# A change to a kernel

A Trainium2 kernel in raw Bass for eight cores. Each change is traced through the code before it is run; then its result is given, and at the end why.

## The reference

~~~python
import jax, jax.numpy as jnp
from jax import lax
import numpy as np
D_MODEL = 4096
BATCH = 4
SEQ = 2048
DEPTH = 1
MIX_WIDTH = D_MODEL
HEAD_DIM = 128
CONV_WIDTH = MIX_WIDTH // 2
GMLP_WIDTH = MIX_WIDTH - CONV_WIDTH
CONV_GROUPS = CONV_WIDTH // HEAD_DIM
GMLP_HEADS = GMLP_WIDTH // HEAD_DIM
CONV_K = 3
CHUNK = 128
D_FF = 4 * D_MODEL
IN_PROJ_WIDTH = 3 * CONV_WIDTH + 2 * GMLP_WIDTH
EPS = 1e-5
kernel_name = "hybrid_shortconv_gmlp_block"
def rmsnorm(x, g):
    xf = x.astype(jnp.float32)
    inv = lax.rsqrt(jnp.mean(xf * xf, axis=-1, keepdims=True) + EPS)
    return (xf * inv * g.astype(jnp.float32)).astype(x.dtype)
def short_conv_mixer(b_gate, c_gate, h_in, conv_w):
    h = c_gate * h_in
    S = h.shape[1]
    hp = jnp.pad(h, ((0, 0), (CONV_K - 1, 0), (0, 0)))
    y = conv_w[0] * hp[:, 0:S]
    for k in range(1, CONV_K):
        y = y + conv_w[k] * hp[:, k:k + S]
    return b_gate * y
def chunked_spatial_gating(u, v, spatial_w, spatial_b):
    bsz, S, _ = v.shape
    n_chunks = S // CHUNK
    causal = jnp.tril(jnp.ones((CHUNK, CHUNK), dtype=bool))
    w = jnp.where(causal[None], spatial_w, jnp.zeros((), spatial_w.dtype))
    vc = v.reshape(bsz, n_chunks, CHUNK, GMLP_HEADS, HEAD_DIM)
    s = jnp.einsum('hts,bcshd->bcthd', w, vc) + spatial_b.T[None, None, :, :, None]
    return u * s.reshape(bsz, S, GMLP_WIDTH)
def setup_inputs(seed: int = 0) -> dict:
    key = jax.random.key(seed)
    ks = jax.random.split(key, 13)
    f32 = jnp.float32
    x = jax.random.normal(ks[0], (BATCH, SEQ, D_MODEL), f32)
    mix_norm_g = 1.0 + 0.02 * jax.random.normal(ks[1], (DEPTH, D_MODEL), f32)
    w_in = jax.random.normal(ks[2], (DEPTH, D_MODEL, IN_PROJ_WIDTH), f32) * D_MODEL ** -0.5
    conv_w = jax.random.normal(ks[3], (DEPTH, CONV_K, CONV_WIDTH), f32) * CONV_K ** -0.5
    spatial_w = jax.random.normal(ks[4], (DEPTH, GMLP_HEADS, CHUNK, CHUNK), f32) * (0.5 * CHUNK ** -0.5)
    spatial_b = 1.0 + 0.02 * jax.random.normal(ks[5], (DEPTH, GMLP_HEADS, CHUNK), f32)
    conv_out_norm_g = 1.0 + 0.02 * jax.random.normal(ks[6], (DEPTH, CONV_WIDTH), f32)
    gmlp_out_norm_g = 1.0 + 0.02 * jax.random.normal(ks[7], (DEPTH, GMLP_WIDTH), f32)
    w_out = jax.random.normal(ks[8], (DEPTH, MIX_WIDTH, D_MODEL), f32) * MIX_WIDTH ** -0.5
    mlp_norm_g = 1.0 + 0.02 * jax.random.normal(ks[9], (DEPTH, D_MODEL), f32)
    w_up = jax.random.normal(ks[10], (DEPTH, D_MODEL, D_FF), f32) * D_MODEL ** -0.5
    w_down = jax.random.normal(ks[11], (DEPTH, D_FF, D_MODEL), f32) * D_FF ** -0.5
    final_norm_g = 1.0 + 0.02 * jax.random.normal(ks[12], (D_MODEL,), f32)
    return {"x": x, "mix_norm_g": mix_norm_g, "w_in": w_in, "conv_w": conv_w,
            "spatial_w": spatial_w, "spatial_b": spatial_b,
            "conv_out_norm_g": conv_out_norm_g, "gmlp_out_norm_g": gmlp_out_norm_g,
            "w_out": w_out, "mlp_norm_g": mlp_norm_g, "w_up": w_up, "w_down": w_down,
            "final_norm_g": final_norm_g}
def reference(x, mix_norm_g, w_in, conv_w, spatial_w, spatial_b, conv_out_norm_g,
              gmlp_out_norm_g, w_out, mlp_norm_g, w_up, w_down, final_norm_g):
    split_points = [CONV_WIDTH, 2 * CONV_WIDTH, 3 * CONV_WIDTH, 3 * CONV_WIDTH + GMLP_WIDTH]
    h = x
    for l in range(DEPTH):
        xn = rmsnorm(h, mix_norm_g[l])
        proj = jnp.einsum('bsd,de->bse', xn, w_in[l])
        b_gate, c_gate, h_in, u, v = jnp.split(proj, split_points, axis=-1)
        y_a = short_conv_mixer(b_gate, c_gate, h_in, conv_w[l])
        y_b = chunked_spatial_gating(jax.nn.gelu(u), jax.nn.gelu(v),
                                     spatial_w[l], spatial_b[l])
        y = jnp.concatenate([rmsnorm(y_a, conv_out_norm_g[l]),
                             rmsnorm(y_b, gmlp_out_norm_g[l])], axis=-1)
        h = h + jnp.einsum('bse,ed->bsd', y, w_out[l])
        xn = rmsnorm(h, mlp_norm_g[l])
        a = jnp.square(jax.nn.relu(jnp.einsum('bsd,df->bsf', xn, w_up[l])))
        h = h + jnp.einsum('bsf,fd->bsd', a, w_down[l])
    return rmsnorm(h, final_norm_g)
~~~

## The kernel

This version passes the check below. Parts that the changes do not touch are left out, as marked.

~~~python
import numpy as np
from contextlib import ExitStack
import concourse.bass as bass
import concourse.mybir as mybir
from concourse.bass_utils import run_bass_kernel_spmd
F32 = mybir.dt.float32
BF16 = mybir.dt.bfloat16
AF = mybir.ActivationFunctionType
ALU = mybir.AluOpType
AXX = mybir.AxisListType.X
D = 4096
TOK = 1024
HT = 512
KC = 32
CW = 2048
DFF = 16384
EPS = 1e-5
NP = 16
NRS = 17
PSZ = 7
NPAR = 177
PL = {1: 0, 2: 1, 7: 2, 5: 3, 4: 4, 3: 5, 6: 6}
Q11, Q21, Q12, Q22 = 5, 6, 3, 4
STEPS = [(1, 0, "s0"), (4, 1, "s1"), (5, 2, "a1"), (7, 0, "s2"), (2, 1, "a0"), (3, 2, "s3"), (6, 0, "s4")]
SUMS = [("a0", "a1", 1), ("b0", "a0", -1), ("b0", "a1", 1), ("b1", "a1", -1), ("a0", "b1", 1)]
SUM_AT = {0: 0, 1: 1, 3: 2, 5: 3, 6: 4}
CB, CC, CH, CU, CV = 0, 16, 32, 48, 64
NCL = 4
def visit_list():
    v = []
    std = [(2 * j, 2 * j + 1) for j in range(NP)]
    for hp in range(8):
        v.append(("v", hp, std, CV + 2 * hp, CV + 2 * hp + 1))
        v.append(("u", hp, std, CU + 2 * hp, CU + 2 * hp + 1))
    for j in range(16):
        v.append(("ch", j, std, CC + j, CH + j))
        if j >= NCL and j % 2:
            v.append(("b", j - 1, std, CB + j - 1, CB + j))
    yp = [(16 + 2 * j, 17 + 2 * j) for j in range(8)] + [(2 * j, 2 * j + 1) for j in range(8)]
    for i in range(16):
        v.append(("out", i, yp, 2 * i, 2 * i + 1))
    for f in range(64):
        v.append(("up", f, std, 2 * f, 2 * f + 1))
    for s in range(64):
        ps = [(s + i) % 64 for i in range(NP)]
        n = s % 16
        v.append(("dn", s, [(2 * p, 2 * p + 1) for p in ps], 2 * n, 2 * n + 1))
    return v
WMAT = {"v": "in", "u": "in", "ch": "in", "b": "in", "out": "out", "up": "up", "dn": "dn"}
class Tok:
    __slots__ = ("sem", "val")
    def __init__(self, sem, val):
        self.sem = sem
        self.val = val
class Buf:
    regions = {}
    def __init__(self, name, region=None, lo=0, size=0):
        self.name = name
        self.region = region
        self.lo, self.hi = lo, lo + size
        self.w = None
        self.r = {}
        if region is not None:
            Buf.regions.setdefault(region, []).append(self)
    def over(self):
        if self.region is None:
            return [self]
        return [b for b in Buf.regions[self.region] if b.lo < self.hi and self.lo < b.hi]
class DmaSem:
    def __init__(self, sem):
        self.sem = sem
        self.val = 0
class Prog:
    def __init__(self, nc, es):
        Buf.regions = {}
        self.nc = nc
        self.q = {e: [] for e in ("pe", "act", "dve", "pool", "sp")}
        self.sems = {}
        for e in ("pe", "act", "dve", "pool"):
            self.sems[e] = es.enter_context(nc.semaphore("c_" + e))
        self.cnt = {e: 0 for e in self.sems}
        self.waited = {}
    def wait(self, eng, tok):
        if tok is None:
            return
        key = (eng, id(tok.sem))
        if self.waited.get(key, 0) >= tok.val:
            return
        self.waited[key] = tok.val
        sem, val = tok.sem, tok.val
        self.q[eng].append(lambda e: e.wait_ge(sem, val))
    def deps(self, eng, reads, writes):
        own = self.sems["pe"] if eng == "pe" else None
        for b in reads:
            self.wait(eng, b.w)
        for b in writes:
            for o in b.over():
                if o.w is not None and o.w.sem is not own:
                    self.wait(eng, o.w)
                for t in list(o.r.values()):
                    if t.sem is not own:
                        self.wait(eng, t)
    def commit(self, tok, reads, writes):
        for b in reads:
            old = b.r.get(id(tok.sem))
            if old is None or old.val < tok.val:
                b.r[id(tok.sem)] = tok
        for b in writes:
            b.w = tok
            b.r = {}
    def op(self, eng, fn, reads=(), writes=()):
        return self.group(eng, [fn], reads, writes)
    def group(self, eng, fns, reads=(), writes=(), cols=()):
        self.deps(eng, reads, writes)
        self.cnt[eng] += 1
        sem = self.sems[eng]
# ... lines 117 to 119 left out
        last = fns[-1]
        self.q[eng].append(lambda e: last(e).then_inc(sem, 1))
        self.commit(tok, reads, writes)
        for b in cols:
            b.w = tok
        return tok
    def pe(self, fns, reads=(), writes=()):
        return self.group("pe", fns, reads, writes)
    def act(self, fn, reads=(), writes=(), cols=()):
        return self.group("act", [fn], reads, writes, cols)
    def dve(self, fn, reads=(), writes=()):
        return self.group("dve", [fn], reads, writes)
    def dma(self, eng, dsem, fn, reads=(), writes=()):
        self.deps(eng, reads, writes)
        dsem.val += 16
        sem = dsem.sem
        tok = Tok(sem, dsem.val)
        self.q[eng].append(lambda e: fn(e).then_inc(sem, 16))
        self.commit(tok, reads, writes)
        return tok
def build_nc():
    nc = bass.Bass("TRN2", target_bir_lowering=False)
    dt_in = lambda n, s: nc.dram_tensor(n, s, F32, kind="ExternalInput").ap()
    V = visit_list()
    NV = len(V)
# ... lines 145 to 158 left out
    out = nc.dram_tensor("out", [KC, 128, TOK], F32, kind="ExternalOutput").ap()
    h_d = nc.dram_tensor("h_d", [KC, 128, TOK], F32).ap()
    y_d = nc.dram_tensor("y_d", [KC, 128, TOK], F32).ap()
    b0_d = nc.dram_tensor("b0_d", [NCL, 128, TOK], F32).ap()
    hp_d = nc.dram_tensor("hp_d", [NP, 128, PSZ * HT], BF16).ap()
    a_d = nc.dram_tensor("a_d", [DFF // 256, 128, PSZ * HT], BF16).ap()
    with ExitStack() as es:
        sb = lambda n, s, d: es.enter_context(nc.sbuf_tensor(n, s, d))
        P = Prog(nc, es)
        newsem = lambda n: DmaSem(es.enter_context(nc.semaphore(n)))
        R_BYTES = NRS * PSZ * HT * 2
        T_BYTES = 28672
        RR = sb("RR", [128, R_BYTES // 4], F32)
        WA = [sb("WA%d" % i, [128, 4096], BF16) for i in range(3)]
        WB = [sb("WB%d" % i, [128, 4096], BF16) for i in range(2)]
        SU = sb("SU", [128, 5 * 1024], F32)
        TT = sb("TT", [128, T_BYTES // 4], F32)
        pcol = sb("pcol", [128, NPAR], F32)
        pst = [es.enter_context(nc.psum_tensor("ps%d" % i, [128, 512], F32)) for i in range(8)]
        B_ps = [Buf("ps%d" % i) for i in range(8)]
        def view(t, reg, name, lo, n, dt=F32):
            sz = n * (4 if dt == F32 else 2)
            ap = t[:, lo // 4:(lo + sz + 3) // 4]
            if dt != F32:
                ap = ap.bitcast(dt)[:, 0:n]
            return ap, Buf(name, reg, lo, sz)
        def tv(name, lo, n, dt=F32):
            assert lo + n * (4 if dt == F32 else 2) <= T_BYTES, name
            return view(TT, "T", name, lo, n, dt)
        def th(name, lo):
            ap, _ = view(TT, "T", name, lo, TOK)
            return ap, [Buf("%s_%d" % (name, h), "T", lo + h * 2048, 2048) for h in range(2)]
        SLOT = PSZ * HT * 2
        R = RR[:].bitcast(BF16).rearrange("p (s c) -> p s c", c=PSZ * HT)
        B_R = [[Buf("R%d_%d" % (s, q), "R", s * SLOT + q * HT * 2, HT * 2) for q in range(PSZ)]
               for s in range(NRS)]
        def plane(s, q, n=1):
            return R[:, s, q * HT:(q + n) * HT]
        SPO = 16 * SLOT
        def spv(name, lo, n, dt=F32):
            assert lo + n * (4 if dt == F32 else 2) <= SLOT, name
            return view(RR, "R", name, SPO + lo, n, dt)
        B_WA = [Buf("WA%d" % i) for i in range(3)]
        B_WB = [Buf("WB%d" % i) for i in range(2)]
# ... lines 203 to 206 left out
        inv, B_inv = th("inv", 0)
        sqacc, B_sqa = th("sqacc", 4096)
        m1, B_m1 = tv("m1", 8192, HT)
        m4, B_m4 = tv("m4", 10240, HT)
# ... lines 211 to 231 left out
        B_hf = [Buf("hf0", "T", 16392, 2048), Buf("hf1", "T", 16392 + 2048, 2048)]
# ... lines 233 to 250 left out
        fin = [view(RR, "R", "fin%d" % i, i * 4096, TOK) for i in range(29)]
# ... lines 252 to 256 left out
        B_hp = [Buf("hp%d" % i) for i in range(NP)]
        B_ad = [Buf("a_d%d" % i) for i in range(DFF // 256)]
# ... lines 259 to 265 left out
        s_misc = {n: newsem("s_" + n) for n in ("spw", "par", "xh", "idt")}
        s_bias = [newsem("s_bias%d" % i) for i in range(2)]
        s_ys = [newsem("s_ys%d" % i) for i in range(4)]
# ... lines 269 to 272 left out
        s_st = [newsem("s_st%d" % i) for i in range(2)]
        s_R = [newsem("s_R%d" % i) for i in range(NRS)]
        s_fl = [newsem("s_fl%d" % i) for i in range(29)]
        s_o = [newsem("s_o%d" % i) for i in range(KC)]
        deferred = []
        def defer(n, fn):
            deferred.append([n, fn])
        def tick():
            for it in deferred:
                it[0] -= 1
            for it in [i for i in deferred if i[0] <= 0]:
                deferred.remove(it)
                it[1]()
        def flush():
            while deferred:
                tick()
        def tt(eng, o, a, b, op, reads, writes):
            return P.op(eng, lambda e: e.tensor_tensor(out=o, in0=a, in1=b, op=op), reads=reads, writes=writes)
        ADD, SUB, MUL, MAX = ALU.add, ALU.subtract, ALU.mult, ALU.max
        def act(o, i, func, reads, writes, **kw):
            P.act(lambda e: e.activation(out=o, in_=i, func=func, **kw), reads=reads, writes=writes)
        mb = {"n": 0}
        def misc_bank():
            i = 6 + mb["n"] % 2
            mb["n"] += 1
            return pst[i], B_ps[i]
        def mm1(bnk, lo, n, pairs, reads, bb, first=True, last=True):
            fns = []
            for i, (l, r) in enumerate(pairs):
                fns.append(lambda e, l=l, r=r, i=i: e.matmul(
                    bnk[:, lo:lo + n], lhsT=l, rhs=r, start=first and i == 0,
                    stop=last and i == len(pairs) - 1))
            P.pe(fns, reads=reads, writes=[bb])
        def col_sums(src, bsrc, h):
            bnk, bb = misc_bank()
            mm1(bnk, 0, HT, [(ones, src[:, h * HT:(h + 1) * HT])], [bsrc[h], B_const], bb)
            return bnk, bb
        def rms_row(src, bsrc, dst, bdst, width):
            for h in range(2):
                s = slice(h * HT, (h + 1) * HT)
                bnk, bb = col_sums(src, bsrc, h)
                act(dst[:, s], bnk[:], AF.Sqrt, [bb], [bdst[h]], scale=1.0 / width, bias=EPS)
                P.dve(lambda e, s=s: e.reciprocal(out=dst[:, s], in_=dst[:, s]), reads=[bdst[h]], writes=[bdst[h]])
        def zero(ap, bufs):
            P.dve(lambda e: e.memset(ap, 0.0), writes=bufs)
        def sq_add(src, bsrc, tq, dst, bdst, eng="pool"):
            q, bq = tq
            act(q, src, AF.Square, [bsrc], [bq])
            tt(eng, dst, dst, q, ADD, [bq, bdst], [bdst])
        def combos1(pl3, bp):
            a = pl3[:, 5 * HT:7 * HT].rearrange("p (k t) -> p k t", t=HT)
            P.dve(lambda e: e.tensor_tensor(
                out=pl3[:, 0:2 * HT].rearrange("p (k t) -> p k t", t=HT), in0=a,
                in1=pl3[:, 4 * HT:5 * HT].unsqueeze(1).to_broadcast([128, 2, HT]), op=ADD),
                reads=[bp[5], bp[6], bp[4]], writes=[bp[0], bp[1]])
        def combos2(pl3, bp):
            tt("dve", pl3[:, 2 * HT:3 * HT], pl3[:, 3 * HT:4 * HT], pl3[:, 4 * HT:5 * HT], SUB,
               [bp[3], bp[4]], [bp[2]])
            tt("dve", pl3[:, 6 * HT:7 * HT], pl3[:, 6 * HT:7 * HT], pl3[:, 5 * HT:6 * HT], SUB,
               [bp[6], bp[5]], [bp[6]])
            tt("dve", pl3[:, 3 * HT:4 * HT], pl3[:, 3 * HT:4 * HT], pl3[:, 5 * HT:6 * HT], ADD,
               [bp[3], bp[5]], [bp[3]])
        def wload(v, which):
            if v >= NV:
                return
            m, i = windex[v]
            if which == 0:
                s, t, b, sem = v % 3, WA, B_WA, s_WA
            else:
                s, t, b, sem = v % 2, WB, B_WB, s_WB
            n = len(V[v][2])
            P.dma("pool", sem[s], lambda e: e.dma_start(out=t[s][:, 0:n * 256], in_=w_st[m][i, which, :, 0:n * 256]),
                  writes=[b[s]])
        def piece(v, name):
            n = len(V[v][2])
            if name[0] == "s":
                a, b = su[int(name[1])]
                return a, b
            t, b = (WA[v % 3], B_WA[v % 3]) if name[0] == "a" else (WB[v % 2], B_WB[v % 2])
            h = int(name[1])
            return t[:, h * n * 128:(h + 1) * n * 128], b
        def wsum(v, i):
            if v >= NV:
                return
            n = len(V[v][2]) * 128
            x, y, sg = SUMS[i]
            (xa, xb), (ya, yb) = piece(v, x), piece(v, y)
            so, sob = su[i]
            tt("dve", so[:, 0:n], xa, ya, ADD if sg > 0 else SUB, [xb, yb], [sob])
        def run_visit(v, slots, cons, gsz=16, halo=None):
            n = len(V[v][2])
            bs = 3 * (v % 2)
            bk = [(pst[bs + i], B_ps[bs + i]) for i in range(3)]
            for st, (pr_, bi, src) in enumerate(STEPS):
                wt, bw = piece(v, src)
                bnk, bb = bk[bi]
                first = pr_ in (1, 4, 5, 6)
                last = pr_ in (7, 2, 3, 6)
                q = PL[pr_]
                for g0 in range(0, n, gsz):
                    g1_ = min(n, g0 + gsz)
                    fns = []
                    wr = [bb]
                    rd = [bw] + [B_R[slots[j]][q] for j in range(g0, g1_)]
                    for j in range(g0, g1_):
                        fns.append(lambda e, j=j, wt=wt, bnk=bnk, q=q, first=first, last=last: e.matmul(
                            bnk[:], lhsT=wt[:, j * 128:(j + 1) * 128], rhs=plane(slots[j], q),
                            start=first and j == 0, stop=last and j == n - 1, skip_group_check=True))
                        if halo is not None and pr_ in halo:
                            hsrc, hb, hfirst, hlast = halo[pr_]
                            fns.append(lambda e, j=j, wt=wt, hsrc=hsrc, hb=hb, hfirst=hfirst, hlast=hlast: e.matmul(
                                pst[hb][:, 0:2], lhsT=wt[:, j * 128:(j + 1) * 128], rhs=hsrc(j),
                                start=hfirst and j == 0, stop=hlast and j == n - 1, skip_group_check=True))
                    if halo is not None and pr_ in halo:
                        wr = wr + [B_ps[halo[pr_][1]]]
                        rd = rd + [B_xhb, B_hs]
                    P.pe(fns, reads=rd, writes=wr)
                if st == 0:
                    act(m1, bnk[:], AF.Copy, [bb], [B_m1])
                elif st == 1:
                    act(m4, bnk[:], AF.Copy, [bb], [B_m4])
                elif st == 2:
                    tt("dve", m4, m4, bnk[:], SUB, [bb, B_m4], [B_m4])
                    cons["d"]()
                elif st == 3:
                    cons["c11"](bnk, bb)
                elif st == 4:
                    cons["c21"](bnk, bb)
                    tt("dve", m1, m1, bnk[:], SUB, [bb, B_m1], [B_m1])
                    tt("dve", m1, m1, m4, ADD, [B_m4, B_m1], [B_m1])
                elif st == 5:
                    cons["c12"](bnk, bb)
                    tt("dve", m1, bnk[:], m1, ADD, [bb, B_m1], [B_m1])
                    cons["g"]()
                else:
                    cons["c22"](bnk, bb)
                if st in SUM_AT:
                    wsum(v + 1, SUM_AT[st])
                if st == 4:
                    wload(v + 3, 0)
                if st == 6:
                    wload(v + 3, 1)
                tick()
        nop = lambda: None
        P.dma("act", s_misc["par"], lambda e: e.dma_start(out=pcol[:], in_=par), writes=[B_const])
        B_pcol = B_const
        def xload(k):
            a, b = xst[k % 5]
            P.dma("sp", s_x[k % 5], lambda e: e.dma_start(out=a, in_=xT[k]), writes=[b])
# ... lines 422 to 430 left out
        def xq(k):
            return Q12 if k % 2 else Q11
# ... lines 433 to 447 left out
            def cmm(e, i, k=k, t=t):
                c0 = (k % 8) * 512 + (i // 2) * 128
                return e.matmul(pst[i][:], lhsT=t[:, c0:c0 + 128], rhs=plane(k // 2, xq(k) + i % 2),
                                start=k == 0, stop=k == KC - 1)
# ... lines 452 to 493 left out
        def x_norm():
# ... lines 495 to 511 left out
            for hd in range(2):
                bias_load(hd)
        def bias_load(hd):
            if hd < 16:
                P.dma("sp", s_bias[hd % 2], lambda e: e.dma_start(
                    out=biasb[hd % 2][0], in_=sp_b[hd].partition_broadcast(128)), writes=[biasb[hd % 2][1]])
        defer(1, x_norm)
        hsl = lambda h: slice(h * HT, (h + 1) * HT)
        un = {"n": 0}
        def scaled(dst, bdst, h, bnk, bb, extra):
            if extra is None:
                tt("dve", dst, bnk[:], inv[:, hsl(h)], MUL, [bb, B_inv[h]], [bdst])
            else:
                a, ba = extra
                tt("dve", dst, bnk[:], a, ADD, [bb, ba], [bdst])
                tt("dve", dst, dst, inv[:, hsl(h)], MUL, [bdst, B_inv[h]], [bdst])
        def v_unit(hd, h, bnk, bb, extra):
            g, bg = gu[un["n"] % 2]
            c, bc = gvc[un["n"] % 2]
            un["n"] += 1
            scaled(g, bg, h, bnk, bb, extra)
            act(c, g, AF.Gelu_apprx_tanh, [bg], [bc])
            def transp():
                tb_, tbb = misc_bank()
                fns = [lambda e, ck=ck: e.matmul(tb_[:, ck * 128:(ck + 1) * 128], lhsT=c[:, ck * 128:(ck + 1) * 128],
                                                 rhs=idt, start=True, stop=True) for ck in range(4)]
                P.pe(fns, reads=[bc, B_idt], writes=[tbb])
                o, bo = gvT[hd % 2]
                act(o[:, h * 4:h * 4 + 4, :], tb_[:].rearrange("p (c e) -> p c e", e=128), AF.Copy, [tbb], [bo])
            defer(1, transp)
        def u_unit(hd, h, bnk, bb, extra):
            g, bg = gu[un["n"] % 2]
            t_, bt = tb[un["n"] % 2]
            un["n"] += 1
            scaled(g, bg, h, bnk, bb, extra)
            act(g, g, AF.Gelu_apprx_tanh, [bg], [bg])
            vt, bvt = gvT[hd % 2]
            bias, bbias = biasb[hd % 2]
            def spat():
                sb_, sbb = misc_bank()
                fns = [lambda e, ck=ck: e.matmul(sb_[:, ck * 128:(ck + 1) * 128], lhsT=vt[:, h * 4 + ck, :],
                                                 rhs=wm3[:, hd, :], start=True, stop=True) for ck in range(4)]
                P.pe(fns, reads=[bvt, B_wm], writes=[sbb])
                P.dve(lambda e: e.tensor_tensor(
                    out=t_.rearrange("p (c t) -> p c t", t=128), in0=sb_[:].rearrange("p (c t) -> p c t", t=128),
                    in1=bias.unsqueeze(1).to_broadcast([128, 4, 128]), op=ADD), reads=[sbb, bbias], writes=[bt])
                tt("dve", t_, t_, g, MUL, [bt, bg], [bt])
                y_out(16 + hd, h, t_, bt, sqg[0])
                if h == 1:
                    bias_load(hd + 2)
            if h == 0 and hd % 2 == 0:
                defer(1, spat)
            else:
                spat()
        def y_out(k, h, t_, bt, tq):
            sem = s_ys[un["n"] % 4]
            un["n"] += 1
            P.dma("sp", sem, lambda e: e.dma_start(out=y_d[k, :, hsl(h)], in_=t_), reads=[bt], writes=[B_yd[k][h]])
            sq_add(t_, bt, tq, sqacc[:, hsl(h)], B_sqa[h])
        def unit_cons(unit, hd):
            return {"d": nop, "g": nop,
                    "c11": lambda b, bb: unit(hd, 0, b, bb, (m4, B_m4)),
                    "c21": lambda b, bb: unit(hd, 1, b, bb, None),
                    "c12": lambda b, bb: unit(hd + 1, 0, b, bb, None),
                    "c22": lambda b, bb: unit(hd + 1, 1, b, bb, (m1, B_m1))}
        def norm_b():
            rms_row(sqacc, B_sqa, invb, B_invb, CW)
            zero(sqacc, B_sqa)
        tn = {"n": 0}
        def tmp_next():
            tn["n"] += 1
            return tmp[tn["n"] % 2]
        def ch_cons(j):
            t, bt = t1[j % 2 if j >= NCL else 0]
            lo = [hf[:, 2:2 + HT], hf[:, 2 + HT:2 + TOK]]
            def c11(b, bb):
                tt("dve", lo[0], b[:], m4, ADD, [bb, B_m4], [B_hf[0]])
                tt("dve", lo[0], lo[0], inv[:, hsl(0)], MUL, [B_hf[0], B_inv[0]], [B_hf[0]])
            def c21(b, bb):
                tt("dve", lo[1], b[:], inv[:, hsl(1)], MUL, [bb, B_inv[1]], [B_hf[1]])
            def c12(b, bb):
                tt("dve", lo[0], b[:], lo[0], MUL, [bb, B_hf[0]], [B_hf[0]])
                tt("dve", ht, pst[6][:, 0:2], invh, MUL, [B_ps[6], B_invh], [B_ht])
                tt("dve", hf[:, 0:2], pst[7][:, 0:2], ht, MUL, [B_ps[7], B_ht], [B_hfh])
            def c22(b, bb):
                tt("dve", m1, b[:], m1, ADD, [bb, B_m1], [B_m1])
                tt("dve", lo[1], m1, lo[1], MUL, [B_m1, B_hf[1]], [B_hf[1]])
                if j == 0:
                    norm_b()
                P.dve(lambda e: e.tensor_scalar(out=t, in0=hf[:, 0:TOK], scalar1=cw(0, j), scalar2=None, op0=MUL),
                      reads=B_hf + [B_hfh, B_const], writes=bt)
                for k in (1, 2):
                    P.dve(lambda e, k=k: e.scalar_tensor_tensor(
                        out=t, in0=hf[:, k:k + TOK], scalar=cw(k, j), in1=t, op0=MUL, op1=ADD),
                        reads=B_hf + [B_hfh, B_const] + bt, writes=bt)
                if j < NCL:
                    b0, bb0 = t1[1]
                    tt("dve", t, t, b0, MUL, bt + bb0, bt)
                    for h in range(2):
                        y_out(j, h, t[:, hsl(h)], bt[h], tmp_next())
                    if j + 1 < NCL:
                        b0_load(j + 1)
            return {"d": nop, "g": nop, "c11": c11, "c21": c21, "c12": c12, "c22": c22}
        def b0_load(j):
            a, b = t1[1]
            P.dma("sp", s_b0, lambda e: e.dma_start(out=a, in_=b0_d[j]), reads=B_b0[j], writes=b)
        def b_cons(j):
            def unit(n, h, b, bb, extra):
                t, bt = t1[n % 2]
                if extra is None:
                    tt("dve", t[:, hsl(h)], b[:], t[:, hsl(h)], MUL, [bb, bt[h]], [bt[h]])
                else:
                    x, bx = tmp_next()
                    tt("dve", x, b[:], extra[0], ADD, [bb, extra[1]], [bx])
                    tt("dve", t[:, hsl(h)], x, t[:, hsl(h)], MUL, [bx, bt[h]], [bt[h]])
                y_out(n, h, t[:, hsl(h)], bt[h], tmp_next())
            return unit_cons(unit, j)
        def halo_spec():
            hb3 = xhb.rearrange("p (j r h) -> p j r h", r=2, h=2)
            h3 = hs.rearrange("p (j h) -> p j h", h=2)
            return {4: (lambda j: hb3[:, j, 1, :], 6, True, False), 2: (lambda j: h3[:, j, :], 6, False, True),
                    5: (lambda j: h3[:, j, :], 7, True, False), 3: (lambda j: hb3[:, j, 0, :], 7, False, True)}
# ... lines 634 to 658 left out
        class Ring:
            def __init__(self, bufs, order, src, bsrc):
                self.bufs, self.order, self.src, self.bsrc = bufs, order, src, bsrc
                self.n = 0
            def load(self):
                i = self.n
                self.n += 1
                if i >= len(self.order):
                    return
                k = self.order[i]
                a, b = self.bufs[i % len(self.bufs)]
                P.dma("sp", s_pl[i % len(self.bufs)], lambda e: e.dma_start(out=a, in_=self.src[k]),
                      reads=[self.bsrc[k]] if self.bsrc else [], writes=b)
            def tile(self, i):
                return self.bufs[i % len(self.bufs)]
        def acc_cons(ring, i0, tiles, done):
            (x0, bx0), (x1, bx1) = ring.tile(i0), ring.tile(i0 + 1)
            def store(x, bx, k, i):
                P.dma("sp", s_ps[i % 4], lambda e: e.dma_start(out=h_d[k], in_=x), reads=bx, writes=[B_hd[k]])
                ring.load()
            def d():
                tt("dve", x0[:, hsl(0)], x0[:, hsl(0)], m4, ADD, [bx0[0], B_m4], [bx0[0]])
            def c11(b, bb):
                tt("dve", x0[:, hsl(0)], b[:], x0[:, hsl(0)], ADD, [bb, bx0[0]], [bx0[0]])
                done(0, 0, x0[:, hsl(0)], bx0[0])
            def c21(b, bb):
                tt("dve", x0[:, hsl(1)], b[:], x0[:, hsl(1)], ADD, [bb, bx0[1]], [bx0[1]])
                done(0, 1, x0[:, hsl(1)], bx0[1])
                store(x0, bx0, tiles[0], i0)
            def c12(b, bb):
                tt("dve", x1[:, hsl(0)], b[:], x1[:, hsl(0)], ADD, [bb, bx1[0]], [bx1[0]])
                done(1, 0, x1[:, hsl(0)], bx1[0])
            def g():
                tt("dve", x1[:, hsl(1)], x1[:, hsl(1)], m1, ADD, [bx1[1], B_m1], [bx1[1]])
            def c22(b, bb):
                tt("dve", x1[:, hsl(1)], b[:], x1[:, hsl(1)], ADD, [bb, bx1[1]], [bx1[1]])
                done(1, 1, x1[:, hsl(1)], bx1[1])
                store(x1, bx1, tiles[1], i0 + 1)
            return {"d": d, "g": g, "c11": c11, "c21": c21, "c12": c12, "c22": c22}
        def out_done(i):
            pl3, bp = stg[0]
            def done(r, h, x, bx):
                q = (Q12 if r else Q11) + h
                act(pl3[:, q * HT:(q + 1) * HT], x, AF.Copy, [bx, B_const], [bp[q]], scale=g2[:, 2 * i + r:2 * i + r + 1])
                sq_add(x, bx, sqo[h], sqh2[:, hsl(h)], B_sqh2[h])
                if r == 1 and h == 1:
                    combos1(pl3, bp)
                    combos2(pl3, bp)
                    P.dma("sp", s_st[0], lambda e: e.dma_start(out=hp_d[i], in_=pl3), reads=bp, writes=[B_hp[i]])
            return done
        def h_fill():
            for p in range(NP):
                P.dma("sp", s_R[p], lambda e, p=p: e.dma_start(out=R[:, p, :], in_=hp_d[p]),
                      reads=[B_hp[p]], writes=B_R[p])
            rms_row(sqh2, B_sqh2, inv2m, B_inv2m, D)
        def up_cons(f):
            pl3, bp = stg[f % 2]
            def unit(r, h, b, bb, extra):
                x, bx = rr[h]
                src, bsrc = b[:], bb
                if extra is not None:
                    tt("dve", x, b[:], extra[0], ADD, [bb, extra[1]], [bx])
                    src, bsrc = x, bx
                P.dve(lambda e: e.scalar_tensor_tensor(out=x, in0=src, scalar=0.0, in1=inv2m[:, hsl(h)], op0=MAX,
                                                       op1=MUL), reads=[bsrc, B_inv2m[h]], writes=[bx])
                q = (Q12 if r else Q11) + h
                act(pl3[:, q * HT:(q + 1) * HT], x, AF.Square, [bx], [bp[q]])
            def c22(b, bb):
                unit(1, 1, b, bb, (m1, B_m1))
                def fin_():
                    combos1(pl3, bp)
                    combos2(pl3, bp)
                    P.dma("sp", s_st[f % 2], lambda e: e.dma_start(out=a_d[f], in_=pl3), reads=bp, writes=[B_ad[f]])
                defer(2, fin_)
            return {"d": nop, "g": nop,
                    "c11": lambda b, bb: unit(0, 0, b, bb, (m4, B_m4)),
                    "c21": lambda b, bb: unit(0, 1, b, bb, None),
                    "c12": lambda b, bb: unit(1, 0, b, bb, None),
                    "c22": c22}
        def a_load(q):
            s, p = q % NRS, q % 64
            P.dma("sp", s_R[s], lambda e: e.dma_start(out=R[:, s, :], in_=a_d[p]), reads=[B_ad[p]], writes=B_R[s])
        rings = {}
        def dn_done(s):
            def done(r, h, x, bx):
                if s >= 48:
                    sq_add(x, bx, rr[h], sqf[:, hsl(h)], B_sqf[h])
            return done
        idr = list(range(NP))
        for v, (kind, i, kp, n1, n2) in enumerate(V):
# ... lines 749 to 765 left out
            elif kind == "out":
                if i == 0:
                    y_fill()
                    rings["x"] = Ring(pr, list(range(KC)), xT, None)
                    for _ in range(3):
                        rings["x"].load()
                    zero(sqh2, B_sqh2)
                    gsz = 1
                cons = acc_cons(rings["x"], 2 * i, (n1, n2), out_done(i))
            elif kind == "up":
                if i == 0:
                    flush()
# ... lines 778 to 780 left out
            else:
                if i == 0:
                    flush()
                    for q in range(NRS):
                        a_load(q)
                    rings["h"] = Ring(pd, [k for s in range(64) for k in (2 * (s % 16), 2 * (s % 16) + 1)], h_d, B_hd)
                    for _ in range(4):
                        rings["h"].load()
                    gsz = 1
                if i == 48:
                    zero(sqf, B_sqf)
                slots = [(i + t) % NRS for t in range(NP)]
                cons = acc_cons(rings["h"], 2 * i, (n1, n2), dn_done(i))
            run_visit(v, slots, cons, gsz, halo)
            if kind == "dn" and i + NRS < 79:
                a_load(i + NRS)
        flush()
        rms_row(sqf, B_sqf, invf, B_invf, D)
# ... lines 799 to 804 left out
        for k in range(KC):
            P.wait("sp", Tok(s_o[k].sem, s_o[k].val))
        with nc.Block() as block:
            @block.sync
            def _(e):
                for f in P.q["sp"]:
                    f(e)
            @block.gpsimd
            def _(e):
                for f in P.q["pool"]:
                    f(e)
            @block.tensor
            def _(e):
                for f in P.q["pe"]:
                    f(e)
            @block.scalar
            def _(e):
                for f in P.q["act"]:
                    f(e)
            @block.vector
            def _(e):
                for f in P.q["dve"]:
                    f(e)
# ... lines 828 to 832 left out
    for kind, _, kp, n1, n2 in visit_list():
# ... lines 834 to 875 left out
~~~

## The check

Each version is built for the chip and then run in the instruction-level simulator with its race detector on. The run must end, and the outputs must be finite and agree with the reference within bounds. A version can fail by a data race, a semaphore race, a deadlock, NaN or inf, wrong values, a read of memory that it has not written, or a refusal by the build. The simulator fills memory that was never written with NaN and refuses most reads of bytes that still belong to an earlier tile. The race detector takes semaphore waits and drains, with what follows from them, as order. Queue order serves between TensorE's matmuls and transposes, except in the row-tile case below; on another engine it does not order a compute instruction's write after an earlier compute instruction's read, whatever the distance. It also counts as data races, when nothing orders them, two engines on one PSUM bank and 32-partition quadrant, reads included; two matmuls from different row tiles of one tiling mode into one bank and quadrant; and two Pool instructions in which different Q7 cores both read or both write the same 16 partitions, the cores being counted from each operand's start partition. A wait on an engine's compute instruction covers its earlier compute instructions. Most reads of SBUF or PSUM bytes last written under another tensor's name are refused, padding included.

## Change 1, to the kernel above

~~~diff
--- before.py
+++ after.py
@@ -21,9 +21,9 @@
 NPAR = 177
 PL = {1: 0, 2: 1, 7: 2, 5: 3, 4: 4, 3: 5, 6: 6}
 Q11, Q21, Q12, Q22 = 5, 6, 3, 4
-STEPS = [(1, 0, "s0"), (4, 1, "s1"), (5, 2, "a1"), (7, 0, "s2"), (2, 1, "a0"), (3, 2, "s3"), (6, 0, "s4")]
-SUMS = [("a0", "a1", 1), ("b0", "a0", -1), ("b0", "a1", 1), ("b1", "a1", -1), ("a0", "b1", 1)]
-SUM_AT = {0: 0, 1: 1, 3: 2, 5: 3, 6: 4}
+STEPS = [(1, 0, "s0"), (5, 1, "a1"), (7, 2, "s1"), (4, 0, "s2"), (3, 1, "s3"), (2, 0, "a0"), (6, 2, "s4")]
+SUMS = [("a0", "a1", 1), ("b0", "a1", 1), ("b0", "a0", -1), ("b1", "a1", -1), ("a0", "b1", 1)]
+SUM_AT = {0: 0, 2: 1, 3: 2, 4: 3, 6: 4}
 CB, CC, CH, CU, CV = 0, 16, 32, 48, 64
 NCL = 4
 def visit_list():
@@ -160,8 +160,8 @@
     h_d = nc.dram_tensor("h_d", [KC, 128, TOK], F32).ap()
     y_d = nc.dram_tensor("y_d", [KC, 128, TOK], F32).ap()
     b0_d = nc.dram_tensor("b0_d", [NCL, 128, TOK], F32).ap()
-    hp_d = nc.dram_tensor("hp_d", [NP, 128, PSZ * HT], BF16).ap()
-    a_d = nc.dram_tensor("a_d", [DFF // 256, 128, PSZ * HT], BF16).ap()
+    hp_d = nc.dram_tensor("hp_d", [NP, 128, 4 * HT], BF16).ap()
+    a_d = nc.dram_tensor("a_d", [DFF // 256, 128, 4 * HT], BF16).ap()
     with ExitStack() as es:
         sb = lambda n, s, d: es.enter_context(nc.sbuf_tensor(n, s, d))
         P = Prog(nc, es)
@@ -326,7 +326,7 @@
                 in1=pl3[:, 4 * HT:5 * HT].unsqueeze(1).to_broadcast([128, 2, HT]), op=ADD),
                 reads=[bp[5], bp[6], bp[4]], writes=[bp[0], bp[1]])
         def combos2(pl3, bp):
-            tt("dve", pl3[:, 2 * HT:3 * HT], pl3[:, 3 * HT:4 * HT], pl3[:, 4 * HT:5 * HT], SUB,
+            tt("dve", pl3[:, 2 * HT:3 * HT], pl3[:, 4 * HT:5 * HT], pl3[:, 3 * HT:4 * HT], SUB,
                [bp[3], bp[4]], [bp[2]])
             tt("dve", pl3[:, 6 * HT:7 * HT], pl3[:, 6 * HT:7 * HT], pl3[:, 5 * HT:6 * HT], SUB,
                [bp[6], bp[5]], [bp[6]])
@@ -366,8 +366,8 @@
             for st, (pr_, bi, src) in enumerate(STEPS):
                 wt, bw = piece(v, src)
                 bnk, bb = bk[bi]
-                first = pr_ in (1, 4, 5, 6)
-                last = pr_ in (7, 2, 3, 6)
+                first = pr_ in (1, 5, 7, 4)
+                last = pr_ in (1, 3, 2, 6)
                 q = PL[pr_]
                 for g0 in range(0, n, gsz):
                     g1_ = min(n, g0 + gsz)
@@ -387,33 +387,32 @@
                         wr = wr + [B_ps[halo[pr_][1]]]
                         rd = rd + [B_xhb, B_hs]
                     P.pe(fns, reads=rd, writes=wr)
-                if st == 0:
-                    act(m1, bnk[:], AF.Copy, [bb], [B_m1])
-                elif st == 1:
-                    act(m4, bnk[:], AF.Copy, [bb], [B_m4])
-                elif st == 2:
-                    tt("dve", m4, m4, bnk[:], SUB, [bb, B_m4], [B_m4])
-                    cons["d"]()
-                elif st == 3:
-                    cons["c11"](bnk, bb)
-                elif st == 4:
-                    cons["c21"](bnk, bb)
-                    tt("dve", m1, m1, bnk[:], SUB, [bb, B_m1], [B_m1])
-                    tt("dve", m1, m1, m4, ADD, [B_m4, B_m1], [B_m1])
-                elif st == 5:
-                    cons["c12"](bnk, bb)
-                    tt("dve", m1, bnk[:], m1, ADD, [bb, B_m1], [B_m1])
-                    cons["g"]()
-                else:
-                    cons["c22"](bnk, bb)
+                cons[st](bnk, bb)
                 if st in SUM_AT:
                     wsum(v + 1, SUM_AT[st])
-                if st == 4:
+                if st == 5:
                     wload(v + 3, 0)
                 if st == 6:
                     wload(v + 3, 1)
                 tick()
-        nop = lambda: None
+        def base_cons(c11, c12, c21, c22):
+            def s0(b, bb):
+                act(m1, b[:], AF.Copy, [bb], [B_m1])
+            def s1(b, bb):
+                tt("dve", m1, m1, b[:], SUB, [bb, B_m1], [B_m1])
+            def s3(b, bb):
+                tt("dve", m1, b[:], m1, ADD, [bb, B_m1], [B_m1])
+                c11(m1, B_m1)
+            def s4(b, bb):
+                tt("dve", m4, b[:], m1, ADD, [bb, B_m1], [B_m4])
+                c12(b[:], bb)
+            def s5(b, bb):
+                tt("dve", m4, m4, b[:], SUB, [bb, B_m4], [B_m4])
+                c21(b[:], bb)
+            def s6(b, bb):
+                tt("dve", m4, b[:], m4, ADD, [bb, B_m4], [B_m4])
+                c22(m4, B_m4)
+            return [s0, s1, s1, s3, s4, s5, s6]
         P.dma("act", s_misc["par"], lambda e: e.dma_start(out=pcol[:], in_=par), writes=[B_const])
         B_pcol = B_const
         def xload(k):
@@ -518,18 +517,12 @@
         defer(1, x_norm)
         hsl = lambda h: slice(h * HT, (h + 1) * HT)
         un = {"n": 0}
-        def scaled(dst, bdst, h, bnk, bb, extra):
-            if extra is None:
-                tt("dve", dst, bnk[:], inv[:, hsl(h)], MUL, [bb, B_inv[h]], [bdst])
-            else:
-                a, ba = extra
-                tt("dve", dst, bnk[:], a, ADD, [bb, ba], [bdst])
-                tt("dve", dst, dst, inv[:, hsl(h)], MUL, [bdst, B_inv[h]], [bdst])
-        def v_unit(hd, h, bnk, bb, extra):
+        yn = {"n": 0}
+        def v_unit(hd, h, src, bsrc):
             g, bg = gu[un["n"] % 2]
             c, bc = gvc[un["n"] % 2]
             un["n"] += 1
-            scaled(g, bg, h, bnk, bb, extra)
+            tt("dve", g, src, inv[:, hsl(h)], MUL, [bsrc, B_inv[h]], [bg])
             act(c, g, AF.Gelu_apprx_tanh, [bg], [bc])
             def transp():
                 tb_, tbb = misc_bank()
@@ -538,12 +531,12 @@
                 P.pe(fns, reads=[bc, B_idt], writes=[tbb])
                 o, bo = gvT[hd % 2]
                 act(o[:, h * 4:h * 4 + 4, :], tb_[:].rearrange("p (c e) -> p c e", e=128), AF.Copy, [tbb], [bo])
-            defer(1, transp)
-        def u_unit(hd, h, bnk, bb, extra):
+            defer(2, transp)
+        def u_unit(hd, h, src, bsrc):
             g, bg = gu[un["n"] % 2]
             t_, bt = tb[un["n"] % 2]
             un["n"] += 1
-            scaled(g, bg, h, bnk, bb, extra)
+            tt("dve", g, src, inv[:, hsl(h)], MUL, [bsrc, B_inv[h]], [bg])
             act(g, g, AF.Gelu_apprx_tanh, [bg], [bg])
             vt, bvt = gvT[hd % 2]
             bias, bbias = biasb[hd % 2]
@@ -559,21 +552,15 @@
                 y_out(16 + hd, h, t_, bt, sqg[0])
                 if h == 1:
                     bias_load(hd + 2)
-            if h == 0 and hd % 2 == 0:
-                defer(1, spat)
-            else:
-                spat()
+            defer(1, spat)
         def y_out(k, h, t_, bt, tq):
-            sem = s_ys[un["n"] % 4]
-            un["n"] += 1
+            sem = s_ys[yn["n"] % 4]
+            yn["n"] += 1
             P.dma("sp", sem, lambda e: e.dma_start(out=y_d[k, :, hsl(h)], in_=t_), reads=[bt], writes=[B_yd[k][h]])
             sq_add(t_, bt, tq, sqacc[:, hsl(h)], B_sqa[h])
         def unit_cons(unit, hd):
-            return {"d": nop, "g": nop,
-                    "c11": lambda b, bb: unit(hd, 0, b, bb, (m4, B_m4)),
-                    "c21": lambda b, bb: unit(hd, 1, b, bb, None),
-                    "c12": lambda b, bb: unit(hd + 1, 0, b, bb, None),
-                    "c22": lambda b, bb: unit(hd + 1, 1, b, bb, (m1, B_m1))}
+            return base_cons(lambda x, bx: unit(hd, 0, x, bx), lambda x, bx: unit(hd + 1, 0, x, bx),
+                             lambda x, bx: unit(hd, 1, x, bx), lambda x, bx: unit(hd + 1, 1, x, bx))
         def norm_b():
             rms_row(sqacc, B_sqa, invb, B_invb, CW)
             zero(sqacc, B_sqa)
@@ -584,18 +571,16 @@
         def ch_cons(j):
             t, bt = t1[j % 2 if j >= NCL else 0]
             lo = [hf[:, 2:2 + HT], hf[:, 2 + HT:2 + TOK]]
-            def c11(b, bb):
-                tt("dve", lo[0], b[:], m4, ADD, [bb, B_m4], [B_hf[0]])
-                tt("dve", lo[0], lo[0], inv[:, hsl(0)], MUL, [B_hf[0], B_inv[0]], [B_hf[0]])
-            def c21(b, bb):
-                tt("dve", lo[1], b[:], inv[:, hsl(1)], MUL, [bb, B_inv[1]], [B_hf[1]])
-            def c12(b, bb):
-                tt("dve", lo[0], b[:], lo[0], MUL, [bb, B_hf[0]], [B_hf[0]])
+            def c11(x, bx):
+                tt("dve", lo[0], x, inv[:, hsl(0)], MUL, [bx, B_inv[0]], [B_hf[0]])
+            def c12(x, bx):
+                tt("dve", lo[0], x, lo[0], MUL, [bx, B_hf[0]], [B_hf[0]])
+            def c21(x, bx):
+                tt("dve", lo[1], x, inv[:, hsl(1)], MUL, [bx, B_inv[1]], [B_hf[1]])
                 tt("dve", ht, pst[6][:, 0:2], invh, MUL, [B_ps[6], B_invh], [B_ht])
                 tt("dve", hf[:, 0:2], pst[7][:, 0:2], ht, MUL, [B_ps[7], B_ht], [B_hfh])
-            def c22(b, bb):
-                tt("dve", m1, b[:], m1, ADD, [bb, B_m1], [B_m1])
-                tt("dve", lo[1], m1, lo[1], MUL, [B_m1, B_hf[1]], [B_hf[1]])
+            def c22(x, bx):
+                tt("dve", lo[1], x, lo[1], MUL, [bx, B_hf[1]], [B_hf[1]])
                 if j == 0:
                     norm_b()
                 P.dve(lambda e: e.tensor_scalar(out=t, in0=hf[:, 0:TOK], scalar1=cw(0, j), scalar2=None, op0=MUL),
@@ -611,19 +596,14 @@
                         y_out(j, h, t[:, hsl(h)], bt[h], tmp_next())
                     if j + 1 < NCL:
                         b0_load(j + 1)
-            return {"d": nop, "g": nop, "c11": c11, "c21": c21, "c12": c12, "c22": c22}
+            return base_cons(c11, c12, c21, c22)
         def b0_load(j):
             a, b = t1[1]
             P.dma("sp", s_b0, lambda e: e.dma_start(out=a, in_=b0_d[j]), reads=B_b0[j], writes=b)
         def b_cons(j):
-            def unit(n, h, b, bb, extra):
+            def unit(n, h, src, bsrc):
                 t, bt = t1[n % 2]
-                if extra is None:
-                    tt("dve", t[:, hsl(h)], b[:], t[:, hsl(h)], MUL, [bb, bt[h]], [bt[h]])
-                else:
-                    x, bx = tmp_next()
-                    tt("dve", x, b[:], extra[0], ADD, [bb, extra[1]], [bx])
-                    tt("dve", t[:, hsl(h)], x, t[:, hsl(h)], MUL, [bx, bt[h]], [bt[h]])
+                tt("dve", t[:, hsl(h)], src, t[:, hsl(h)], MUL, [bsrc, bt[h]], [bt[h]])
                 y_out(n, h, t[:, hsl(h)], bt[h], tmp_next())
             return unit_cons(unit, j)
         def halo_spec():
@@ -671,30 +651,46 @@
                       reads=[self.bsrc[k]] if self.bsrc else [], writes=b)
             def tile(self, i):
                 return self.bufs[i % len(self.bufs)]
-        def acc_cons(ring, i0, tiles, done):
+        def acc_cons(ring, i0, tiles, done, first, last):
             (x0, bx0), (x1, bx1) = ring.tile(i0), ring.tile(i0 + 1)
+            X = {11: (x0[:, hsl(0)], bx0[0]), 21: (x0[:, hsl(1)], bx0[1]),
+                 12: (x1[:, hsl(0)], bx1[0]), 22: (x1[:, hsl(1)], bx1[1])}
             def store(x, bx, k, i):
                 P.dma("sp", s_ps[i % 4], lambda e: e.dma_start(out=h_d[k], in_=x), reads=bx, writes=[B_hd[k]])
                 ring.load()
-            def d():
-                tt("dve", x0[:, hsl(0)], x0[:, hsl(0)], m4, ADD, [bx0[0], B_m4], [bx0[0]])
-            def c11(b, bb):
-                tt("dve", x0[:, hsl(0)], b[:], x0[:, hsl(0)], ADD, [bb, bx0[0]], [bx0[0]])
-                done(0, 0, x0[:, hsl(0)], bx0[0])
-            def c21(b, bb):
-                tt("dve", x0[:, hsl(1)], b[:], x0[:, hsl(1)], ADD, [bb, bx0[1]], [bx0[1]])
-                done(0, 1, x0[:, hsl(1)], bx0[1])
+            def add(eng, d, s_, op):
+                (a, ba), (c, bc) = X[d], s_
+                tt(eng, a, a, c, op, [ba, bc], [ba])
+            def step(d, op, fin=None):
+                def f(b, bb):
+                    add("dve", d, (b[:], bb), op)
+                    if fin:
+                        fin()
+                return f
+            def f0(b, bb):
+                if first:
+                    add("pool", 22, X[11], SUB)
+                    add("pool", 22, X[12], SUB)
+                    add("pool", 22, X[21], ADD)
+                add("dve", 11, (b[:], bb), ADD)
+            def e11():
+                done(0, 0, *X[11])
+                if last:
+                    add("pool", 22, X[11], ADD)
+            def e12():
+                done(1, 0, *X[12])
+                if last:
+                    add("pool", 22, X[12], ADD)
+            def e21():
+                done(0, 1, *X[21])
                 store(x0, bx0, tiles[0], i0)
-            def c12(b, bb):
-                tt("dve", x1[:, hsl(0)], b[:], x1[:, hsl(0)], ADD, [bb, bx1[0]], [bx1[0]])
-                done(1, 0, x1[:, hsl(0)], bx1[0])
-            def g():
-                tt("dve", x1[:, hsl(1)], x1[:, hsl(1)], m1, ADD, [bx1[1], B_m1], [bx1[1]])
-            def c22(b, bb):
-                tt("dve", x1[:, hsl(1)], b[:], x1[:, hsl(1)], ADD, [bb, bx1[1]], [bx1[1]])
-                done(1, 1, x1[:, hsl(1)], bx1[1])
+                if last:
+                    add("dve", 22, X[21], SUB)
+            def e22():
+                done(1, 1, *X[22])
                 store(x1, bx1, tiles[1], i0 + 1)
-            return {"d": d, "g": g, "c11": c11, "c21": c21, "c12": c12, "c22": c22}
+            return [f0, step(11, SUB), step(11, SUB), step(11, ADD, e11), step(12, ADD, e12), step(21, ADD, e21),
+                    step(22, ADD, e22)]
         def out_done(i):
             pl3, bp = stg[0]
             def done(r, h, x, bx):
@@ -702,42 +698,37 @@
                 act(pl3[:, q * HT:(q + 1) * HT], x, AF.Copy, [bx, B_const], [bp[q]], scale=g2[:, 2 * i + r:2 * i + r + 1])
                 sq_add(x, bx, sqo[h], sqh2[:, hsl(h)], B_sqh2[h])
                 if r == 1 and h == 1:
-                    combos1(pl3, bp)
-                    combos2(pl3, bp)
-                    P.dma("sp", s_st[0], lambda e: e.dma_start(out=hp_d[i], in_=pl3), reads=bp, writes=[B_hp[i]])
+                    P.dma("sp", s_st[0], lambda e: e.dma_start(out=hp_d[i], in_=pl3[:, 3 * HT:]), reads=bp[3:],
+                          writes=[B_hp[i]])
             return done
+        def pair_load(s_, src, bsrc):
+            P.dma("sp", s_R[s_], lambda e: e.dma_start(out=R[:, s_, 3 * HT:], in_=src), reads=[bsrc],
+                  writes=B_R[s_][3:])
+        def pair_sums(s_):
+            combos1(R[:, s_, :], B_R[s_])
+            combos2(R[:, s_, :], B_R[s_])
         def h_fill():
             for p in range(NP):
-                P.dma("sp", s_R[p], lambda e, p=p: e.dma_start(out=R[:, p, :], in_=hp_d[p]),
-                      reads=[B_hp[p]], writes=B_R[p])
+                pair_load(p, hp_d[p], B_hp[p])
+            for p in range(NP):
+                pair_sums(p)
             rms_row(sqh2, B_sqh2, inv2m, B_inv2m, D)
         def up_cons(f):
             pl3, bp = stg[f % 2]
-            def unit(r, h, b, bb, extra):
+            def unit(r, h, src, bsrc):
                 x, bx = rr[h]
-                src, bsrc = b[:], bb
-                if extra is not None:
-                    tt("dve", x, b[:], extra[0], ADD, [bb, extra[1]], [bx])
-                    src, bsrc = x, bx
                 P.dve(lambda e: e.scalar_tensor_tensor(out=x, in0=src, scalar=0.0, in1=inv2m[:, hsl(h)], op0=MAX,
                                                        op1=MUL), reads=[bsrc, B_inv2m[h]], writes=[bx])
                 q = (Q12 if r else Q11) + h
                 act(pl3[:, q * HT:(q + 1) * HT], x, AF.Square, [bx], [bp[q]])
-            def c22(b, bb):
-                unit(1, 1, b, bb, (m1, B_m1))
-                def fin_():
-                    combos1(pl3, bp)
-                    combos2(pl3, bp)
-                    P.dma("sp", s_st[f % 2], lambda e: e.dma_start(out=a_d[f], in_=pl3), reads=bp, writes=[B_ad[f]])
-                defer(2, fin_)
-            return {"d": nop, "g": nop,
-                    "c11": lambda b, bb: unit(0, 0, b, bb, (m4, B_m4)),
-                    "c21": lambda b, bb: unit(0, 1, b, bb, None),
-                    "c12": lambda b, bb: unit(1, 0, b, bb, None),
-                    "c22": c22}
+            def c22(x, bx):
+                unit(1, 1, x, bx)
+                P.dma("sp", s_st[f % 2], lambda e: e.dma_start(out=a_d[f], in_=pl3[:, 3 * HT:]), reads=bp[3:],
+                      writes=[B_ad[f]])
+            return base_cons(lambda x, bx: unit(0, 0, x, bx), lambda x, bx: unit(1, 0, x, bx),
+                             lambda x, bx: unit(0, 1, x, bx), c22)
         def a_load(q):
-            s, p = q % NRS, q % 64
-            P.dma("sp", s_R[s], lambda e: e.dma_start(out=R[:, s, :], in_=a_d[p]), reads=[B_ad[p]], writes=B_R[s])
+            pair_load(q % NRS, a_d[q % 64], B_ad[q % 64])
         rings = {}
         def dn_done(s):
             def done(r, h, x, bx):
@@ -771,7 +762,7 @@
                         rings["x"].load()
                     zero(sqh2, B_sqh2)
                     gsz = 1
-                cons = acc_cons(rings["x"], 2 * i, (n1, n2), out_done(i))
+                cons = acc_cons(rings["x"], 2 * i, (n1, n2), out_done(i), True, True)
             elif kind == "up":
                 if i == 0:
                     flush()
@@ -783,6 +774,8 @@
                     flush()
                     for q in range(NRS):
                         a_load(q)
+                    for q in range(NRS):
+                        pair_sums(q)
                     rings["h"] = Ring(pd, [k for s in range(64) for k in (2 * (s % 16), 2 * (s % 16) + 1)], h_d, B_hd)
                     for _ in range(4):
                         rings["h"].load()
@@ -790,7 +783,9 @@
                 if i == 48:
                     zero(sqf, B_sqf)
                 slots = [(i + t) % NRS for t in range(NP)]
-                cons = acc_cons(rings["h"], 2 * i, (n1, n2), dn_done(i))
+                cons = acc_cons(rings["h"], 2 * i, (n1, n2), dn_done(i), i < 16, i >= 48)
+            if kind == "dn" and 0 < i and i + NRS - 1 < 79:
+                defer(4, lambda i=i: pair_sums((i + NRS - 1) % NRS))
             run_visit(v, slots, cons, gsz, halo)
             if kind == "dn" and i + NRS < 79:
                 a_load(i + NRS)
~~~

### Trace

1. Hunks in order.
 - `STEPS`, `SUMS`, `SUM_AT`: the order of the seven products, their banks, the weight sums and when each is formed.
 - `hp_d`, `a_d`: DRAM rows shrink from 7 to 4 planes.
 - `combos2`: plane 2 becomes plane 4 minus plane 3.
 - `first`/`last` in `run_visit`: matmul start and stop flags; `cons` becomes a list indexed by step; `wload(v + 3, 0)` moves from step 4 to step 5.
 - `base_cons`: new arithmetic on `m1`, `m4`.
 - `v_unit`, `u_unit`, `y_out`: `scaled` goes; deferrals of 2 and 1; separate counter `yn` for `s_ys`.
 - `ch_cons`, `b_cons`: reads move; halo banks 6 and 7 are read in `c21`.
 - `acc_cons`: Pool and DVE updates of quarter 22, with `first` and `last`.
 - `out_done`, `pair_load`, `pair_sums`, `h_fill`, `up_cons`, `a_load`: sums formed after the load.
 - Main loop: `pair_sums` on 17 slots, a `defer(4, ...)` per dn visit, new flags to `acc_cons`.

2. Are the products right? Call the products M1 to M7. Planes 5, 6, 3, 4 hold X11, X21, X12, X22, with a0=W11, a1=W22, b0=W21, b1=W12. Product 7 now uses plane 2 = X22−X12 and s1 = b0+a1, so bank 2 holds −M7. Product 4 uses s2 = b0−a0, which is W21−W11. Bank 0: M1 (start and stop), then M4 (start), then M2 added. Bank 1: M5, then M3. Bank 2: −M7, then M6. The flags `first = pr_ in (1, 5, 7, 4)` and `last = pr_ in (1, 3, 2, 6)` match.

3. `base_cons`: m1 = M1−M5+M7 after step 2, +M4 at step 3 gives C11. Step 4: bank 1 = M5+M3 = C12 and m4 = C11+C12. Step 5: bank 0 = M4+M2 = C21, subtracted from m4. Step 6: m4 += M6−M7 yields M1−M2+M3+M6 = C22. The arithmetic is right. Bank 0 is restarted at step 3 after the ACT copy of step 0; `deps` takes that read token through `B_ps`.

4. Weight timing. For visit v+1 the sums s0 to s4 are formed at steps 0, 2, 3, 4, 6 of visit v, just after those steps' matmuls used the same `su` slot. s0 is used at 0, s1 at 2, s2 at 3, s3 at 4, s4 at 6, so each overwrite follows its reader. a0 is last used at step 5, where `wload(v + 3, 0)` now stands. `wload(v + 3, 1)` follows `wsum(v + 1, 4)`, the last reader of that WB half. No fault.

5. Is the halo complete when read? Products 5, 4, 3, 2 run at steps 1, 3, 4, 5. Banks 6 and 7 are complete by step 5, and `c21` runs at step 5, reading `pst[6]`, `pst[7]` with their Bufs. Closed by `B_ps[6]`, `B_ps[7]` in the reads.

6. Deferrals. A `defer(2, transp)` made at step 3 fires at the end of step 4; the next unit using that `gvc` buffer is at step 5. One made at step 6 fires at the end of step 0 of the u visit, before u's first `spat` at step 3. `defer(1, spat)` fires in its own step. With `yn`, u output n and n+2 share a `tb` buffer, so n is complete before n+2 is issued, and n+4 reuses its semaphore later. Across the u-to-ch boundary outputs 30, 31 and 34, 35 share semaphores; the order there depends on left-out buffer offsets, so a small doubt remains.

7. Plane traffic. `pair_load` fills planes 3 to 6, `combos1` then writes 0 and 1 from originals 4, 5, 6, and `combos2` writes 2, 6, 3. For dn visit i=1 the deferred call sums slot (1+16)%17 = 0, loaded by `a_load(17)` after visit 0. Visit 1 uses slots 1 to 16, and visit 2 uses slot 0 as its last. The bounds agree: i+16<79 against (i−1)+17<79. The 4-plane source and destination have equal shapes. The x and y fills are partly left out; the printed sums suffice only if they call these helpers.

8. `acc_cons` algebra. With `first`, quarter 22 becomes h22−h11−h12+h21 on Pool, before DVE adds to 11. With `last`, the new 11 and 12 are added and the new 21 subtracted, giving h22+C22. Pool operands are SBUF, and `deps` orders each Pool access against DVE and ACT by Buf tokens.

9. Is the new 21 still in the tile when subtracted? `e21` reads:
 `store(x0, bx0, tiles[0], i0)` and then `if last: add("dve", 22, X[21], SUB)`.
 `store` ends with `ring.load()`, which writes `self.bufs[i % len(self.bufs)]`. So the subtraction is emitted after a DMA into some ring buffer. Is it x0's? For dn, `for _ in range(4): rings["h"].load()` makes n = 4, and each store adds one load. At visit s, x0 is tile 2s, and its store loads tile 2s+4. This is x0's own buffer if `pd` has four buffers.

10. The size of `pd` is in left-out lines, so a bound is needed. Named tensors per partition: RR 17×7168 = 121856; WA 24576; WB 16384; SU 20480; TT 28672; pcol 708; total 212676. The Trainium skill's SBUF page gives about 208 KiB usable (about 212,800), leaving about 150 bytes. No further 4096-byte tile fits outside these. In dn, RR holds 17 live slots, WA and WB stream weights, and SU holds five 4096-byte sums. TT must also hold m1 and m4 (4096, declared at 8192 to 12288; before the change `run_visit` uses them in dn too, with the same `pd`), `sqf` (4096) and `rr[0]`, `rr[1]` (4096). That leaves 16384 bytes, four tiles. Four preloads need at least four. So `pd` has four.

11. Trace s=48, tile 96, buffer 0. Step 5: DVE adds C21 to X21, ACT squares it, the store DMA reads x0. `ring.load()` has n=100, buffer 100%4 = 0, `order[100]` = tile 4 (s=50). The DMA waits for the store's read and commits its token as the new `w` of both halves of `bx0`. Then the DVE subtraction reads `bc` = `bx0[1]`, waits on that load, and subtracts half 1 of h tile 4 instead of this tile's 21. It is ordered, so there is no race, and it ends, since the load needs only work emitted earlier.

12. Result: quarter 22 of the second tile is off by the difference of two unrelated rows. The loaded values are finite. Tile 97 is then squared and stored so. This repeats for s=48 to 61; at 62 and 63 the order of 128 entries is exhausted and nothing is loaded. In the out phase three preloads would do the same for a `pr` of three buffers, on every visit whose store still loads; that count is unseen.

13. Other uses after a store: `e22` stores last and touches nothing afterwards. `e11` and `e12` run before any store of their tiles. For s<48 the subtraction is absent, so dn accumulates properly until then.

14. Forecast: waits are derived from the same Bufs, so the misplaced read is synchronised with the wrong data. The dn fault is met on every schedule, with finite values and large errors in half the tokens of many output rows. A semaphore question at the u-to-ch boundary is only possible. Wrong values are expected.

Verdict before the run: it gives wrong values (chance of passing: 6 in 100).

### Result

The version gave wrong values.

~~~text
output 0 (4, 2048, 4096): relative error 6.846e-01 (under 2e-2 is asked for); farthest at (3, 700, 2222): -4.816646099090576 for 1.6996151208877563
~~~

## Trying a fix

Steps 9 to 12. In (3, 700, 2222), feature 2222 lies in tile 17, the second of a pair, and position 700 is likely in the second half of a core's 1024 tokens: quarter 22. The 6.846e-01 fits subtracting a reloaded `X[21]`; the subtraction must precede `store`.

~~~diff
--- before.py
+++ after.py
@@ -684,7 +684,7 @@
             def e21():
                 done(0, 1, *X[21])
-                store(x0, bx0, tiles[0], i0)
                 if last:
                     add("dve", 22, X[21], SUB)
+                store(x0, bx0, tiles[0], i0)
             def e22():
                 done(1, 1, *X[22])
~~~

The subtraction now commits its read of `bx0[1]` before `ring.load()`, so the refill waits for it and quarter 22 becomes h22+C22. `e22` and the Pool additions already precede their stores. No count, buffer or space total changes, and no wait cycle arises. The seven products and their sums agree on recount. The remaining risk is a second value fault in the left-out fills, masked by the large error. Chance of passing: 92 in 100.

The patched version passed the check.

The pass confirms the order of the read and the refill, and, with it, the left-out fills that the forecast kept as a risk. It does not show the size of `pd` or `pr`. The patched version was not run on a chip. The patch cures the fault: the refill now waits for the subtraction, because it overwrites what the subtraction reads; the store only reads x0 and does not wait for it. The whole change stays. The printed lines show no second place to mend.

## Why change 1 failed

The deciding rule comes from the code: `deps` takes its order from emission, so a read emitted after a refill gets the refill. Before the change `c21` also ended in `store`, but nothing read x0 after it, and that protected these lines. A chip would compute the same wrong values, since the waits enforce that order (not run).

The trace in hindsight. The forecast of wrong values was right, and steps 9 to 11 decided it. Their numbers hold on a recount: 212676 bytes with about 150 left, entry 100 in buffer 0, `order[100]` = tile 4, and step 12's last refill at s = 61 (entry 126). Step 10 reached four buffers by a space sum over left-out lines, with the dtypes of `rr` and `sqf` assumed; the result fits it but does not print it. Step 12's remark on `pr` stays unproved; if it has three buffers, the same repair covers it. The pass of the patched version clears step 6's semaphore doubt for the check, since it keeps those lines. Step 7's reservation about the left-out fills is settled there too.

To carry over. When a change adds a read of a ring tile, check that it is emitted before the call that stores the tile and refills the ring: dependency tracking by emission orders a late read after the refill and hands it the new data without a race.
